# A change to a kernel

A Trainium2 kernel in raw Bass. Each change is traced through the code before it is run; then its result is given, and at the end why.

## The inputs

From the reference program:

~~~python
D_MODEL = 1024
BATCH = 1
SEQ = 1024
DEPTH = 2
CONV_WIDTH = D_MODEL // 2
CONV_HEADS = 8
CONV_K = 3
POOL_WIDTH = D_MODEL // 2
POOL_WINDOWS = (2, 4, 8, 16)
POOL_GROUPS = len(POOL_WINDOWS)
POOL_GROUP_DIM = POOL_WIDTH // POOL_GROUPS
MIX_WIDTH = CONV_WIDTH + POOL_WIDTH
IN_COLS = 4 * CONV_WIDTH + 2 * POOL_WIDTH
NORM_EPS = 1e-6
DEPTH_2 = 1
CHUNK = 64
Q_BLOCK = 128
GMLP_BLOCK = 128
A_GROUPS = 4
A_GDIM = 64
A_WIDTH = A_GROUPS * A_GDIM
B_HEADS = 4
B_QK_DIM = 64
B_V_DIM = 2 * B_QK_DIM
B_WIDTH = B_HEADS * B_V_DIM
C_HEADS = 4
C_HEAD_DIM = 64
C_WIDTH = C_HEADS * C_HEAD_DIM
IDX_HEADS = 8
IDX_DIM = 32
TOPK_MAX = 256
MIX_WIDTH_2 = A_WIDTH + B_WIDTH + C_WIDTH
FFN_HIDDEN = -(-8 * D_MODEL // (3 * 256)) * 256
OFF_A_U = 0
OFF_A_V = OFF_A_U + A_WIDTH
OFF_B_Q = OFF_A_V + A_WIDTH
OFF_B_K = OFF_B_Q + B_HEADS * 2 * B_QK_DIM
OFF_B_V = OFF_B_K + B_HEADS * 2 * B_QK_DIM
OFF_C_Q = OFF_B_V + B_WIDTH
OFF_C_K = OFF_C_Q + C_WIDTH
OFF_C_V = OFF_C_K + C_WIDTH
def setup_inputs(seed=0):
    out = dict(first_inputs(seed))
    for name, value in second_inputs(seed + 1).items():
        if name != "x":
            out[name + "_2"] = value
    return out
def setup_inputs(seed=0):
    import zlib
    import numpy as np
    out = dict(_drawn_inputs(seed))
    spreads = {}
    factors = {'gmlp_b_s_2': 3.404,
     'gmlp_ln_g_2': 7.49,
     'gmlp_ln_b_2': 37.571,
     'lam_q1_2': 4.993,
     'lam_k1_2': 3.666,
     'lam_k2_2': 3.278,
     'diff_subln_g_2': 5.303,
     'ln1_b_2': 2.675,
     'ln2_b_2': 2.84}
    for name, (base, spread) in spreads.items():
        noise = np.random.default_rng([zlib.crc32(name.encode()), seed]).standard_normal(out[name].shape)
        drawn = base * np.exp(spread * noise) if base else spread * noise
        out[name] = jnp.asarray(drawn.astype(out[name].dtype))
    for name, factor in factors.items():
        out[name] = (out[name] * factor).astype(out[name].dtype)
    return out
~~~

## The kernel

This version passes the check below. Parts that the changes do not touch are left out, as marked.

~~~python
import math
from contextlib import ExitStack, contextmanager
import concourse.bass as bass
from concourse import mybir
FP32 = mybir.dt.float32
FP32R = mybir.dt.float32r
INT32 = mybir.dt.int32
BF16 = mybir.dt.bfloat16
ALU = mybir.AluOpType
ACT = mybir.ActivationFunctionType
AX = mybir.AxisListType
P = 128
D = 1024
T = 1024
KT = D // P
TT = T // P
HALF = 512
LAYERS = 2
CW = D // 2
CB = CW // P
TAPS = 3
WINDOWS = (2, 4, 8, 16)
PAD = 8
# ... lines 24 to 94 left out
def bits_in_unit(n):
    at = sum(BITS_IN_V) + sum(k for n_, k in BITS_IN_UNIT.items() if n_ < n)
    return range(at, at + BITS_IN_UNIT.get(n, 0))
# ... lines 98 to 112 left out
        self.sem, self.base = sem, base
    def at(self, n):
        return self.sem, self.base + n
class Tally:
    def __init__(self, eng, sem, start=0):
        self.eng, self.sem, self.n, self.off = eng, sem, start, 0
# ... lines 119 to 138 left out
def build(nc, x, c, w_ada, b_ada, g_pre, w_in, w_conv, w_pool, pool_scale, w_out, g_post,
# ... lines 140 to 149 left out
    x_one = nc.dram_tensor("x_one", [P, KT, T], FP32).ap()
    w_ada_v = w_ada.rearrange("l (p t) n -> l p t n", t=KT)
    with ExitStack() as ctx:
# ... lines 153 to 172 left out
        mod = sb("mod", [P, LAYERS, 3 * KT])
        pre_gain = sb("pre_gain", [P, LAYERS, KT])
        post_gain = sb("post_gain", [P, LAYERS, KT])
# ... lines 176 to 192 left out
        with over() as t:
            xT = t("xT", [P, KT, T])
            yT = t("yT", [P, KT, T])
            u_buf = t("u_buf", [P, T])
            cu = t("cu", [P, TAPS - 1 + T])
            conv = t("conv", [P, T])
            gate_buf = t("gate_buf", [P, T])
            p_buf = t("p_buf", [P, PAD + T])
            win_a = t("win_a", [P, PAD + T])
            win_b = t("win_b", [P, PAD + T])
            gp_buf = t("gp_buf", [P, T])
            wpool_sb = t("wpool_sb", [P, LAYERS * len(WINDOWS), P])
# ... lines 205 to 207 left out
        with over() as t:
# ... lines 209 to 212 left out
            for n, w in enumerate((TAPS - 1 + T, T, T, PAD + T, PAD + T, PAD + T, T)):
# ... lines 214 to 299 left out
        late_piece, late_sum = [sq, sq_sum], sq_odd
        ada_sum, shift_sum = conv, u_buf
        scale_row, shift_row = cu[0:1, TAPS - 1:TAPS - 1 + T], p_buf[0:1, PAD:PAD + T]
        x_junk = [u_buf[:], gate_buf[:], gp_buf[:], sq[:], sq_odd[:], win_a[:, PAD:], win_b[:, PAD:], p_buf[:, PAD:]]
        bank = [ctx.enter_context(nc.psum_tensor(f"pair{i}", [P, T], FP32)) for i in range(4)]
# ... lines 305 to 324 left out
        o_copied, sq_ready, sq_added = sem("o_copied"), sem("sq_ready"), sem("sq_added")
# ... lines 326 to 329 left out
        late_used, late_col, late_taken = sem("late_used"), sem("late_col"), sem("late_taken")
# ... lines 331 to 339 left out
        ROW_G_PRE = ROW_B_ADA + LAYERS * 3 * KT
        ROW_G_POST = ROW_G_PRE + LAYERS * KT
        ROW_CONV = ROW_G_POST + LAYERS * KT
        ROW_PSCALE = ROW_CONV + LAYERS * TAPS * CB
        N_ROWS = ROW_PSCALE + LAYERS * CB
# ... lines 345 to 349 left out
        U_IDX = LAYERS * UL
# ... lines 351 to 360 left out
        SP_X, SP_MIX = 4 * LAYERS * KT, (4 * LAYERS + 2) * KT
# ... lines 362 to 383 left out
        x_stored, x_again = Again(c_loaded, 16), Again(lam_loaded, 16 * 4)
# ... lines 385 to 402 left out
        def half(a):
            return slice(a * HALF, (a + 1) * HALF)
        def x_square(k):
            return (u_buf, conv, gate_buf, cu[:, TAPS - 1:])[k // 2][:, half(k % 2)]
# ... lines 407 to 449 left out
        def p1_buf(p):
            return rstd2_diag[:, half(p % 2)]
        def down_weight(hi, a, n):
            if a < 2:
                return (early_hi if hi else early_lo)[:, a, 0:n]
            return (w_hi if hi else w_lo)[(U_DOWN + a) % 2][:, 0:n]
        def f_tile(hi, f):
            g = max(n for n in range(len(GROUPS)) if F_AT[n] <= f)
            k = f - F_AT[g]
            if g == 0:
                return (act_hi if hi else act_lo)[:, 2 * k:2 * k + 2, half(0)]
            a = ((f_hi, f_lo), (act_hi, act_lo))[1 - g % 2][0 if hi else 1]
            return a[:, k, :].rearrange("p (h t) -> p h t", h=2)
        def down_tiles(a):
            return GROUPS[a // KT]
        def u_blocks(l):
            return l * UL + P1_LOOP + 2
        def u_out(l):
            return u_blocks(l) + 2 * LP
        def last_of(l):
# ... lines 470 to 482 stand in the diff
        def b_slot(hi, g):
            n = SLOT_OF[g % BLOCKS]
            if n == 4:
                return (spare_hi if hi else spare_los[g // BLOCKS])[:]
            return (w_hi if hi else w_lo)[n // 2][:, KB * (n % 2):KB * (n % 2 + 1), :]
        def b_total(g):
            n, at = SLOT_OF[g % BLOCKS], KB * (1 - g // BLOCKS)
            return wpool_sb[:, at:at + KB, :] if n == 4 else w_total[:, KB * n:KB * (n + 1), :]
        def b_raw(row, part):
            return w_raw[row][:, KB * part:KB * (part + 1), :]
        def b_source(i):
            return ((0, 0), (1, 1), (0, 1))[i]
        def b_free(eng, p, i):
            g = MS * p + i
            n = g % BLOCKS
            if SLOT_BEFORE[n] is not None:
                eng.wait_ge(*b_done.at(g - n + SLOT_BEFORE[n] + 1))
            elif SLOT_OF[n] < 4:
                eng.wait_ge(unit_done, 2 + u_blocks(p // LP) - 1 + SLOT_OF[n] // 2)
        def b_landed(eng, p, row):
# ... lines 503 to 509 left out
        D_RAW = {d: d_halves(xT[:, 2 * n], xT[:, 2 * n + 1]) for n, d in enumerate((T4, T1, T2, T3))}
# ... lines 511 to 514 left out
        ROW1 = (cu[:, TAPS - 1:], p_buf[:, PAD:], gate_buf[:])
        ROW2 = (win_b[:, PAD:], gp_buf[:], cu[:, TAPS - 1:])
# ... lines 517 to 534 left out
        def _(sp):
# ... lines 536 to 550 left out
                sp.wait_ge(*b_lo.at(MS * p + 3))
            def load_blocks(p):
                for row, r in enumerate(PAIR_ROLES[kind_of(p)]):
                    l = p // LP
                    if p % LP:
                        blocks_used(p - 1)
                    else:
                        sp.wait_ge(hi_ready, 1 + u_blocks(l) + row)
                        sp.wait_ge(lo_ready, 1 + u_blocks(l) + row)
                    sp.dma_start(w_raw[row][:], w_in_of(l, turn_of(p) - CB * l, r)).then_inc(raw_loaded[row], 16)
            def load_late(l, m):
                s_, t = divmod(KT + m, KT)
                layer, third = divmod(ADA_EARLY + s_, 3)
                if m >= LATE_RING:
                    sp.wait_ge(late_used, KT + m - LATE_RING + 1)
                sp.wait_ge(y_conv, 1 + CB * (l + 1))
                sp.wait_ge(y_pool, 1 + CB * (l + 1))
                sp.dma_start(late_ring[m % LATE_RING], w_ada_v[layer, :, t, third * D:(third + 1) * D])\
                  .then_inc(late_ready(m)[0], 16)
            def load_out(l, n):
                if n < 2:
# ... lines 572 to 580 stand in the diff
                load(l * UL + P1_UNITS + n, n % 2, w_out_v[l, :, :, n % KT * P:(n % KT + 1) * P])
            for l in range(LAYERS):
                for q in range(P1_LOOP):
                    if l == 0 and q == 1:
                        for t in range(KT):
                            sp.wait_ge(x_tile[t], 16)
                            sp.dma_start(act_region[:, KT + t, :], w_ada_v[0, :, t, 0:D]).then_inc(shift_loaded[t], 16)
                    if l == 0 and q == 2:
                        sp.dma_start(wpool_sb[:, 0:CB, :], w_pool[0].rearrange("g c d -> c g d")).then_inc(small_loaded, 16)
                    load_in(l, l * UL + q, q % 2, 0, HALF_ORDER[q // P1_ROLES][q % P1_ROLES])
                for row, r in enumerate(PAIR_ROLES[0]):
                    load(u_blocks(l) - 2 + row, row, w_in_of(l, 1, r))
                for p in range(LP * l, LP * (l + 1)):
                    load_blocks(p)
                for n in range(2 * KT):
# ... lines 596 to 603 stand in the diff
                        sp.dma_start(vw_raw[:, 4 * s_:4 * s_ + 4, :],
                                     w_in_2v[:, 4 * s_:4 * s_ + 4, OFF_B_V:OFF_B_V + HALF]).then_inc(vw_loaded[s_], 16)
            sp.wait_ge(hi_ready, 1 + U_IDX)
            sp.wait_ge(lo_ready, 1 + U_IDX)
            sp.dma_start(w_raw[0][:, :, 0:IN_W - OFF_I_K], w_in_2v[:, :, OFF_I_K:IN_W])\
              .then_inc(raw_loaded[0], 16)
            load(U_IDX + 1, 1, w_in_2v[:, :, OFF_I_Q:OFF_I_Q + P])
            sp.wait_ge(x_even, KT // 2 * 2 * LAYERS)
            sp.wait_ge(x_odd, KT // 2 * 2 * LAYERS)
            sp.dma_start(x_mid[:, :, half(1)], xT[:, :, half(1)]).then_inc(x_kept, 16)
            load(U_IDX + 2, 0, w_in_2v[:, :, OFF_I_Q + P:OFF_I_K])
            def unit_load(n):
                u = U_PROJ + n
                sp.wait_ge(hi_ready, 1 + u)
                if n < 2:
                    sp.wait_ge(lo_ready, 1 + u)
                else:
                    sp.wait_ge(pool_lo, n - 1)
                src = w_in_2v[:, :, UNIT_COLS[n]:UNIT_COLS[n] + P] if n < N_UNITS else \
                    w_out_2v[:, :, (n - N_UNITS) % KT * P:((n - N_UNITS) % KT + 1) * P]
                sp.dma_start(w_raw[u % 2][:], src).then_inc(raw_loaded[u % 2], 16)
# ... lines 625 to 732 left out
        def _(pool):
# ... lines 734 to 740 left out
            own.did(g.memset(cu[:, 0:TAPS - 1], 0.0))
            for b in (p_buf, win_a, win_b):
                own.did(g.memset(b[:, 0:PAD], 0.0))
# ... lines 744 to 766 left out
                    .then_inc(late_loaded[n % 2], 16)
            pool.wait_ge(late_used, KT)
            def y_sum(l, a, ks):
                for k in ks:
                    pool.wait_ge(sq_ready, (2 * l + a) * KT + k + 1)
                    if k == 0:
                        pool.wait_ge(rstd_spread, 2 if l == 0 else 6)
                        i = g.tensor_copy(sq_sum[:, half(a)], sqs[0][:, half(a)])
                    else:
                        pool.wait_ge(sq_added, (2 * l + a) * (KT - 1) + k)
                        i = g.tensor_tensor(sq_sum[:, half(a)], sq_sum[:, half(a)], sqs[k % 2][:, half(a)], ALU.add)
                    i.then_inc(sq_added, 1)
            def x_odds(l, a, ks):
                for k in ks:
                    pool.wait_ge(y_scaled, (2 * l + a) * (KT // 2) + k // 2 + 1)
                    g.tensor_tensor(xT[:, k, half(a)], xT[:, k, half(a)], yT[:, k, half(a)], ALU.add).then_inc(x_odd, 1)
            for l in range(LAYERS):
                for n in range(KT - 2):
                    pool.wait_ge(s_hi, (4 * l + 2) * KT + n + 1)
                    k = Y_ORDER[n]
                    g.tensor_tensor(act_lo[:, k, half(0)], yT[:, k, half(0)], f32(act_hi[:, k, half(0)]), ALU.subtract)\
# ... lines 788 to 800 stand in the diff
                pool.wait_ge(hi_ready, 1 + u + 2)
                g.tensor_tensor(w_lo[u % 2][:], w_raw[u % 2][:], f32(w_hi[u % 2][:]), ALU.subtract)\
                    .then_inc(pool_lo, 1)
            for n in range(2):
                unit_lo(n)
            for s_ in range(2):
                pool.wait_ge(vw_hi_done, 3 + s_)
                g.tensor_tensor(vw_lo[:, 4 * s_:4 * s_ + 4, :], vw_raw[:, 4 * s_:4 * s_ + 4, :],
                                f32(vw_hi[:, 4 * s_:4 * s_ + 4, :]), ALU.subtract).then_inc(vw_lo_done, 1)
                unit_lo(2 + s_)
            pool.wait_ge(score_added, 4 * len(ROUNDS))
            g.iota(dist_bias[:], pattern=[[-1, T]], base=T - P, channel_multiplier=1,
                   allow_small_or_imprecise_dtypes=True).then_inc(dist_iota, 1)
            unit_lo(4)
            pool.wait_ge(dist_signed, 2)
            g.memset(dist_bias[0:CHUNK, T - CHUNK:T], MASKED).then_inc(dist_ready, 1)
            for n in range(5, N_UNITS):
                unit_lo(n)
            pool.wait_ge(c_taken, TT - 1)
            for n in range(N_UNITS, N_UNITS + 2):
# ... lines 821 to 842 left out
        def _(act):
# ... lines 844 to 892 left out
            def x_squares(a, ks):
                for k in ks:
                    x_updated(0, a, k)
                    A(x_square(k), xT[:, k, half(a)], ACT.Square).then_inc(xsq_ready, 1)
            def x_hi(a, ks):
                for k in ks:
                    x_updated(1, a, k)
                    A(act_hi[:, k, half(a)], xT[:, k, half(a)], ACT.Copy).then_inc(s_hi, 1)
# ... lines 901 to 908 left out
            def role(l, j, r, split=False):
                n = CB * l + j
                if r == 0:
                    act.wait_ge(c_used, 1 + n)
                    A(u_buf[:], bank[0][:], ACT.Copy).then_inc(u_copied, 1)
                if r == 3:
                    act.wait_ge(y_conv, 1 + n)
                    A(gate_buf[:], bank[3][:], ACT.Silu).then_inc(gate_done, 1)
                if r == 4:
# ... lines 918 to 921 left out
                    if split:
                        A(p_buf[:, PAD + HALF:], bank[0][:, half(1)], ACT.Copy).then_inc(p_copied, 1)
                    else:
                        A(p_buf[:, PAD:], bank[0][:], ACT.Copy).then_inc(p_copied, 1)
                if r == 5:
                    act.wait_ge(y_pool, 1 + n)
                    if split:
                        act.wait_ge(gp_half, 2 * l + 1)
                        A(gp_buf[:, half(0)], gp_buf[:, half(0)], ACT.Silu).then_inc(gp_half, 1)
                        A(gp_buf[:, half(1)], bank[1][:, half(1)], ACT.Silu).then_inc(gp_done, 1)
                    else:
                        A(gp_buf[:], bank[1][:], ACT.Silu).then_inc(gp_done, 1)
            def p_first(l):
                act.wait_ge(unit_done, 2 + l * UL + 1)
                act.wait_ge(pooled, 1 + CB * l)
                A(p_buf[:, PAD:PAD + HALF], bank[0][:, half(1)], ACT.Copy).then_inc(p_half, 1)
            def gp_first(l):
                act.wait_ge(unit_done, 2 + l * UL + 2)
                act.wait_ge(y_pool, 1 + CB * l)
                A(gp_buf[:, half(0)], bank[1][:, half(1)], ACT.Copy).then_inc(gp_half, 1)
            def diff_round(l, d, k):
# ... lines 943 to 951 left out
                b = {T2: mod[:, l, KB + k:KB + k + 1], T3: ln_b_diff[:, k:k + 1]}.get(d)
# ... lines 953 to 997 left out
            def gate_half(p):
                act.wait_ge(*row1_made.at(p + 1))
                A(gate_buf[:, half(1)], gate_buf[:, half(1)], ACT.Silu).then_inc(gate_done, 1)
            def gp_silu(p):
                act.wait_ge(*row2a_made.at(p + 1))
                act.wait_ge(*row2b_made.at(p + 1))
                A(gp_buf[:], gp_buf[:], ACT.Silu).then_inc(gp_done, 1)
# ... lines 1005 to 1058 left out
                        b_round(p + 1, 3)
                y1_hi(l, KT - 2)
                out1_hi(l, 1)
                y1_hi(l, KT - 1)
            for r, row in enumerate((scale_row, shift_row)):
                act.wait_ge(row_summed, r + 1)
                A(row, bank[(3, 1)[r]][0:1, :], ACT.Copy).then_inc(row_copied, 1)
                act.wait_ge(raw_loaded[r], 16)
                A(w_hi[r][:], w_raw[r][:], ACT.Copy).then_inc(hi_ready, 1)
                if r == 0:
                    act.wait_ge(par_ready, 2)
                    A(lam[:], lam[:], ACT.Exp).then_inc(lam_exp, 1)
            act.wait_ge(mod_ready, 1)
            in_hi(0, 0, range(KT))
            for l in range(LAYERS):
                base, out0 = l * UL, l * UL + P1_UNITS
                for q in range(P1_ROLES):
                    hi_at(base + q + 2)
                    if q == 0:
                        p_first(l)
                    if q == 1:
# ... lines 1080 to 1088 stand in the diff
                        x_squares(1, range(4 * (q - 1), 4 * q))
                    if l and q == 2:
                        act.dma_start(x_one[:, :, half(1)], xT[:, :, half(1)]).then_inc(x_stored.sem, 16)
                    if l and q == 3:
                        root(4, 1)
                    if l and q == 4:
                        in_hi(1, 1, range(3))
                    if l and q == 5:
                        in_hi(1, 1, range(3, KT))
                act.wait_ge(small_loaded, 16 * (l + 1))
                for q, r in enumerate(HALF_ORDER[1]):
                    hi_at(base + P1_ROLES + q + 2)
                    role(l, 0, r, split=True)
                block_turns(l)
                own.did(A(table[:], ones[:, 0:1], ACT.Sqrt))
                for d in range(KT):
                    hi_at(out0 + d + 2)
                    o_taken(l, 0, d)
                    if d < 2:
                        y_hi(l, 1, range(4 * d, 4 * d + 4))
                for d in range(KT):
# ... lines 1110 to 1115 left out
                    if l == 0 and d == 2:
                        act.dma_start(x_one[:, :, half(0)], xT[:, :, half(0)]).then_inc(x_stored.sem, 16)
# ... lines 1118 to 1123 left out
                    if l and d == 2:
                        act.dma_start(x_mid[:, :, half(0)], xT[:, :, half(0)]).then_inc(x_kept, 16)
# ... lines 1126 to 1469 left out
        def _(dve):
            v = nc.vector
            own = Tally(dve, dve_own)
            for s_ in (c_used, y_conv, pooled, y_pool, f_mul, late_taken):
                dve.sem_inc(s_, 1)
            dve.sem_inc(lo_ready, 2)
            for t in range(TT):
                dve.wait_ge(xT_done, t + 1)
                v.tensor_copy(xT[:, :, t * P:(t + 1) * P], bank[1 + t % 2][:].rearrange("p (k c) -> p k c", c=P))\
# ... lines 1479 to 1536 left out
            def pre(l):
                own.did(v.scalar_tensor_tensor(pre_gain[:, l], mod[:, l, KT:2 * KT], 1.0,
                                               params[:, ROW_G_PRE + l * KT:ROW_G_PRE + (l + 1) * KT],
                                               ALU.add, ALU.mult))
            def post(l):
                own.did(v.tensor_tensor(post_gain[:, l], mod[:, l, 2 * KT:3 * KT],
                                        params[:, ROW_G_POST + l * KT:ROW_G_POST + (l + 1) * KT], ALU.mult))
            pre(0)
            def late_pieces(j, ts):
                for t in ts:
                    dve.wait_ge(late_loaded[t % 2], j * (8 * KT) + 16 * (t // 2 + 1))
                    ada_add(late_sum, late_piece[t % 2][:], t, late_used)
                    dve.wait_ge(late_used, j * KT + t + 1)
            def late_add(m):
                s_, t = divmod(KT + m, KT)
                dve.wait_ge(*late_ready(m))
                ada_add(late_sums[s_], late_ring[m % LATE_RING], t, late_used)
                dve.wait_ge(late_used, KT + m + 1)
            def late_take(s_):
                dve.wait_ge(late_col, s_ + 2)
                at = (ADA_EARLY + s_) * KT
                v.tensor_tensor(mod_all[:, at:at + KT], late_columns[s_], params[:, ROW_B_ADA + at:ROW_B_ADA + at + KT],
                                ALU.add).then_inc(late_taken, 1)
                dve.wait_ge(late_taken, s_ + 2)
# ... lines 1561 to 1569 left out
            def in_scale(l, a, ks):
                dve.wait_ge(rstd_spread, 1 + a if l == 0 else (4, 6)[a])
                for k in ks:
                    v.scalar_tensor_tensor(yT[:, k, half(a)], xT[:, k, half(a)], pre_gain[:, l, k:k + 1],
# ... lines 1574 to 1584 left out
            def y_normed(l, a, ks):
                dve.wait_ge(rstd_spread, 2 + ((1, 3), (5, 6))[l][a])
                dve.wait_ge(o_copied, (2 * l + a + 1) * KT)
                for k in ks:
# ... lines 1589 to 1592 left out
                    else:
                        own.did(i)
                        v.tensor_tensor(xT[:, k, half(a)], xT[:, k, half(a)], yT[:, k, half(a)], ALU.add)\
                            .then_inc(x_even, 1)
            def x_lo(a, ks):
                for k in ks:
                    dve.wait_ge(s_hi, SP_X + a * KT + k + 1)
                    v.tensor_tensor(act_lo[:, k, half(a)], xT[:, k, half(a)], f32(act_hi[:, k, half(a)]), ALU.subtract)\
                        .then_inc(s_lo, 1)
            def role(l, j, r, between=None, step=None):
# ... lines 1603 to 1605 left out
                if r == 1 and step != 1:
                    dve.wait_ge(u_copied, n + 1)
                    v.tensor_tensor(cu[:, TAPS - 1:], bank[1][:], u_buf[:], ALU.mult).then_inc(c_used, 1)
                if r == 1 and step != 0:
                    dve.wait_ge(c_used, 1 + n + 1)
                    tap = ROW_CONV + l * TAPS * CB
                    own.did(v.tensor_scalar(conv[:], cu[:, 0:T], col(tap), None, ALU.mult))
                    for k in range(1, TAPS):
                        own.did(v.scalar_tensor_tensor(conv[:], cu[:, k:k + T], col(tap + k * CB), conv[:],
                                                       ALU.mult, ALU.add))
                if r == 2:
                    v.tensor_tensor(conv[:], bank[2][:], conv[:], ALU.mult).then_inc(b_used, 1)
                    dve.wait_ge(b_used, n + 1)
                if r == 3:
                    dve.wait_ge(gate_done, 1 + n + 1)
                    v.tensor_tensor(yT[:, bass.ds(j, 1), :].rearrange("p a t -> p (a t)"), conv[:], gate_buf[:],
                                    ALU.mult).then_inc(y_conv, 1)
                if r == 4:
                    dve.wait_ge(p_copied, 1 + n + 1)
                    own.did(v.tensor_tensor(win_a[:, PAD:], p_buf[:, PAD:], p_buf[:, PAD - 1:PAD - 1 + T], ALU.add))
                    src, dst = win_a, win_b
                    for k in range(len(WINDOWS) - 1):
                        s = 2 << k
                        own.did(v.scalar_tensor_tensor(dst[:, PAD:], src[:, PAD - s:PAD - s + T],
                                                       win_on[:, k, bass.ds(j, 1)], src[:, PAD:],
                                                       ALU.mult, ALU.add))
                        src, dst = dst, src
                        if between and k == 1:
                            between()
                    own.did(v.tensor_tensor(src[:, PAD:PAD + 16], src[:, PAD:PAD + 16],
                                            win_fix[:, bass.ds(j, 1), :].rearrange("p a t -> p (a t)"), ALU.mult))
                    v.scalar_tensor_tensor(win_a[:, PAD:], src[:, PAD:], win_inv[:, bass.ds(j, 1)], p_buf[:, PAD:],
                                           ALU.mult, ALU.subtract).then_inc(pooled, 1)
                    dve.wait_ge(pooled, 1 + n + 1)
                if r == 5:
                    dve.wait_ge(gp_done, 1 + n + 1)
                    dve.wait_ge(mixed, 1 + n + 1)
                    v.scalar_tensor_tensor(yT[:, bass.ds(CB + j, 1), :].rearrange("p a t -> p (a t)"), bank[2][:],
                                           col(ROW_PSCALE + l * CB), gp_buf[:], ALU.mult, ALU.mult)\
                        .then_inc(y_pool, 1)
                    if l == 0:
# ... lines 1647 to 1653 stand in the diff
                v.tensor_tensor(D_RAW[T2][k], y11, D_RAW[T1][k], ALU.subtract).then_inc(y_diff.sem, 1)
                dve.wait_ge(*y_diff.at(4 * (KB * l + k) + 2))
                v.tensor_tensor(D_RAW[T4][k], y10, D_RAW[T2][k], ALU.subtract).then_inc(y_diff.sem, 1)
                v.tensor_tensor(D_RAW[T3][k], y11, y01, ALU.subtract).then_inc(y_diff.sem, 1)
            def diff_low(l, d, k):
                dve.wait_ge(*y_diff_hi.at(d_count(l, d, k)))
                b = {T2: mod[:, l, KB + k:KB + k + 1], T3: ln_b_diff[:, k:k + 1]}.get(d)
                o, hi = D_LO[d][k], f32(D_HI[d][k])
                if b is None:
                    i = v.tensor_tensor(o, D_RAW[d][k], hi, ALU.subtract)
                else:
                    i = v.scalar_tensor_tensor(o, D_RAW[d][k], b, hi, ALU.add, ALU.subtract)
                i.then_inc(y_diff_lo.sem, 1)
            def b_sum(p, n):
                g = MS * p + 3 + n
                b_free(dve, p, 3 + n)
                if n:
                    dve.wait_ge(*b_summed.at(4 * p + n))
                else:
                    b_landed(dve, p, 0)
                    b_landed(dve, p, 1)
# ... lines 1675 to 1703 left out
            def stage(p, step):
                n, j, l, kind = turn_of(p), turn_of(p) % CB, p // LP, kind_of(p)
                if kind == 0:
                    tap = ROW_CONV + l * TAPS * CB + j
                    if step == 0:
# ... lines 1709 to 1711 left out
                        v.tensor_tensor(cu[:, TAPS - 1:], win_b[:, PAD:], cu[:, TAPS - 1:], ALU.mult).then_inc(c_used, 1)
                        dve.wait_ge(c_used, 1 + n + 1)
                        own.did(v.tensor_scalar(conv[:], cu[:, 0:T], params[:, tap:tap + 1], None, ALU.mult))
                    if step == 1:
                        for k in range(1, TAPS):
                            own.did(v.scalar_tensor_tensor(conv[:], cu[:, k:k + T], params[:, tap + k * CB:tap + k * CB + 1],
                                                           conv[:], ALU.mult, ALU.add))
                if kind == 1:
                    if step == 0:
                        dve.wait_ge(*row1_kept.at(p + 1))
                        dve.wait_ge(*row1_made.at(p + 1))
                        own.did(v.tensor_tensor(win_a[:, PAD:], p_buf[:, PAD:], p_buf[:, PAD - 1:PAD - 1 + T], ALU.add))
                    src, dst = ((win_a, win_b), (win_b, win_a))[step % 2]
                    for k in ((0,), (1, 2), ())[step]:
                        s = 2 << k
                        own.did(v.scalar_tensor_tensor(dst[:, PAD:], src[:, PAD - s:PAD - s + T],
                                                       win_on[:, k, j:j + 1], src[:, PAD:], ALU.mult, ALU.add))
                        src, dst = dst, src
                    if step == 2:
                        own.did(v.tensor_tensor(win_b[:, PAD:PAD + 16], win_b[:, PAD:PAD + 16], win_fix[:, j, :], ALU.mult))
                        v.scalar_tensor_tensor(win_a[:, PAD:], win_b[:, PAD:], win_inv[:, j:j + 1], p_buf[:, PAD:],
                                               ALU.mult, ALU.subtract).then_inc(pooled, 1)
                        dve.wait_ge(pooled, 1 + n + 1)
                if kind == 2:
                    if step == 0:
                        dve.wait_ge(*row2a_made.at(p + 1))
                        v.tensor_tensor(conv[:], cu[:, TAPS - 1:], conv[:], ALU.mult).then_inc(b_used, 1)
                    if step == 1:
                        dve.wait_ge(b_used, n + 1)
                        dve.wait_ge(gate_done, 1 + n + 1)
                        v.tensor_tensor(yT[:, j, :], conv[:], gate_buf[:], ALU.mult).then_inc(y_conv, 1)
# ... lines 1743 to 1747 left out
            def pool_out(p):
# ... lines 1749 to 1752 left out
                v.scalar_tensor_tensor(yT[:, CB + j, :], mix_bank(p)[:], params[:, at:at + 1], gp_buf[:],
# ... lines 1754 to 1818 left out
            lo_at(0)
            dve.wait_ge(ada_col, 2)
            own.did(v.tensor_tensor(mod_all[:, 0:KT], shift_cols, params[:, ROW_B_ADA:ROW_B_ADA + KT], ALU.add))
            dve.wait_ge(ada_col, 3)
            v.tensor_tensor(mod_all[:, 0:KT], mod_all[:, 0:KT], shift_row_cols, ALU.add).then_inc(mod_ready, 1)
            dve.wait_ge(mod_ready, 1)
            in_lo(0, 0, range(4))
            lo_at(1)
            in_lo(0, 0, range(4, KT))
            for l in range(LAYERS):
                base, out0 = l * UL, l * UL + P1_UNITS
                if l == 0:
                    for q in range(P1_ROLES):
                        lo_at(base + q + 2)
                        if q == 0:
                            in_scale(0, 1, range(KT))
                        if q in (1, 2):
                            in_lo(0, 1, range(4 * (q - 1), 4 * q))
                        if q >= 3:
                            late_pieces(0, range(2 * (q - 3), 2 * (q - 2)))
# ... lines 1839 to 1844 stand in the diff
                    lo_at(base + 4)
                    y_normed(0, 1, range(6, KT))
                    lo_at(base + 5)
                    rooted(4, 1)
                    in_scale(1, 1, range(2))
                    for k in range(2, KT):
                        in_lo(1, 1, range(k - 2, k - 1))
                        in_scale(1, 1, range(k, k + 1))
                        if k == 2:
                            lo_at(base + 6)
                        if k == 4:
                            lo_at(base + 7)
                    in_lo(1, 1, range(KT - 2, KT))
                dve.wait_ge(s_lo, (4 * l + 2) * KT)
                own.did(v.tensor_tensor(ln_b_diff[:], mod[:, l, KB:KT], mod[:, l, 0:KB], ALU.subtract))
                for q, r in enumerate((4, None, 1, 2, 3, 5)):
                    if l == 0 or q != 1:
                        lo_at(base + P1_ROLES + q + 2)
                    if r == 3:
                        y_diffs(l, 0)
                        dve.wait_ge(*y_diff.at(4 * KB * l + 4))
                    if r == 5:
                        y_diffs(l, 1)
                    role(l, 0, r, (lambda: lo_at(base + P1_ROLES + 3)) if l and q == 0 else None)
                    if l == 0 and r is None:
                        late_pieces(0, range(6, KT))
                block_turns(l)
                if l == 0:
# ... lines 1873 to 1905 stand in the diff
                            in_lo(1, 0, range(4))
                        if d == 6:
                            in_lo(1, 0, range(4, KT))
                    else:
                        if d in (2, 3):
                            x_lo(0, range(4 * (d - 2), 4 * (d - 1)))
                        if d in (5, 6):
                            s_ = d - 5
                            dve.wait_ge(vw_hi_done, 1 + s_)
# ... lines 1915 to 1920 stand in the diff
                    x_lo(1, range(k - 2, k - 1))
            x_lo(1, range(KT - 2, KT))
            dve.wait_ge(lam_exp, 1)
            own.did(v.tensor_tensor(lam[:, 0:1], lam[:, 1:2], lam[:, 0:1], ALU.subtract))
            own.did(v.tensor_scalar(lam[:, 0:1], lam[:, 0:1], LAM_INIT, None, ALU.subtract))
            own.did(v.tensor_scalar(sub_gain[:], params2[:, ROW2_SUB:N_ROWS2], 1.0 - LAM_INIT, None, ALU.mult))
            own.did(v.memset(bit_val[:], 1))
            own.did(v.tensor_tensor(bit_val[:, 0:BITS], bit_val[:, 0:BITS], bit_no[:, 0:BITS],
                                    ALU.logical_shift_left))
            lo_next(U_IDX, 0, 2, 0)
            dve.wait_ge(iwT_done, 1)
            v.tensor_scalar(index_w[:], bank[3][:, 0:TT * 64].rearrange("p (t c) -> p t c", c=64)[:, :, ID:ID + IH],
                            (IH * ID) ** -0.5, None, ALU.mult).then_inc(iw_ready, 1)
            dve.wait_ge(iw_ready, 1)
            m = 0
            for n, (i, a, w, hh) in enumerate(ROUNDS):
                sc = score[:, sel_at(i) + a:sel_at(i) + a + w]
                for g in range(4):
                    dve.wait_ge(relu_done, m + 1)
                    h = 4 * hh + g
# ... lines 1941 to 2464 left out
        def _(pe):
# ... lines 2466 to 2600 left out
                    if 2 < k < kt - 1:
                        row(1, k - 3)
                for k in range(kt - 4, kt):
                    row(1, k)
            def split_at(n, k, low):
                if low:
                    pe.wait_ge(s_lo, n + k + 1)
                else:
                    pe.wait_ge(s_hi, n + k + 1)
            def mixing(l, j):
                n = CB * l + j
                pe.wait_ge(pooled, 1 + n + 1)
                pe.wait_ge(b_used, n + 1)
                pe.wait_ge(wpool_ready, n + 1)
                for h in range(2):
                    i = mm(bank[2][:, h * HALF:(h + 1) * HALF], wpool_now,
                           win_a[:, PAD + h * HALF:PAD + (h + 1) * HALF], start=True, stop=True)
                i.then_inc(mixed, 1)
                if l == 0:
                    pe.wait_ge(late_used, (j + 1) * KT)
                    pe.wait_ge(gate_done, 1 + n + 1)
                    columns(late_sum, bank[3]).then_inc(late_col, 1)
            def y_stat(l, a, chain):
                pe.wait_ge(sq_added, (2 * l + a + 1) * (KT - 1))
                token_cols(sq_sum, bank[3], a, True, False)
                pe.wait_ge(sq_ready, (2 * l + a + 1) * KT)
                token_cols(sqs[1], bank[3], a, False, True).then_inc(stat_done, 1)
            def late_row(s_):
                pe.wait_ge(late_used, (s_ + 1) * KT)
                columns(late_sums[s_], late_columns[s_]).then_inc(late_col, 1)
            def x_stat(a, k0):
                for k in (k0, k0 + 1):
                    pe.wait_ge(xsq_ready, a * KT + k + 1)
                    for t in range(TT // 2):
                        i = mm(bank[3][:, a * HALF + t:a * HALF + t + 1], x_square(k)[:, t * P:(t + 1) * P], ones[:, 0:1],
                               start=k == 0 and t == 0, stop=k == KT - 1 and t == TT // 2 - 1)
                if k == KT - 1:
                    i.then_inc(stat_done, 1)
            def in_product(p, i):
                g = MS * p + i
                pe.wait_ge(*b_hi.at(g + 1))
                pe.wait_ge(*b_lo.at(g + 1))
                l = p // LP
                first = 1 + CB * l + 1
                if p % LP == 0:
                    if i == 0:
                        pe.wait_ge(y_pool, first)
                    if i == 1:
                        pe.wait_ge(gate_done, first)
                        pe.wait_ge(late_taken, 2)
# ... lines 2651 to 2685 left out
            def block_mixing(p):
# ... lines 2687 to 2689 left out
                for h in range(2):
                    i_ = mm(mix_bank(p)[:, half(h)], wpool_now, win_a[:, PAD + h * HALF:PAD + (h + 1) * HALF],
# ... lines 2692 to 2730 left out
            for l in range(LAYERS):
# ... lines 2732 to 2758 left out
                                      second=lambda: pe.wait_ge(gp_half, 2 * l + 1))
                        continue
                    if r == 4:
                        pe.wait_ge(p_half, l + 1)
                    if r == 1:
                        pe.wait_ge(gp_half, 2 * l + 1)
                    if r == 0:
                        pe.wait_ge(p_copied, 1 + CB * l + 1)
                    if r == 5:
                        pe.wait_ge(c_used, 1 + CB * l + 1)
                    half_product(base + P1_ROLES + q, r % SPLIT, 1,
                                 (lambda k, low: split_at((4 * l + 1) * KT, k, low)) if q == 0 else None)
                mixing(l, 0)
                block_turns(l)
                pe.wait_ge(p_copied, 1 + CB * l + CB)
                for d in range(KT):
                    if d == 1:
                        pe.wait_ge(gp_done, 1 + CB * l + CB)
                    if d >= 2:
                        pe.wait_ge(o_copied, 2 * l * KT + d - 1)
                    if d < 2:
# ... lines 2780 to 2793 stand in the diff
                    chain_spread = None
                    if d == 1:
                        chain_spread = lambda: spread(0, 3 if l == 0 else 7)
                    if l == 0 and d in (3, 4):
                        chain_spread = (lambda: x_stat(0, 2)) if d == 3 else (lambda: x_stat(0, 6))
# ... lines 2799 to 2806 stand in the diff
                        spread(0, 4)
            def v_chunk(n, between=(), middle=None):
                g, t = divmod(n, TT)
                o = bank[g][:, half(t % 2)]
                if n < 2:
                    pe.wait_ge(o_copied, 4 * KT - 1)
                else:
                    pe.wait_ge(vc_copied, n - 1 if n <= TT + 1 else TT + 2 * (n - 1 - TT))
                for k in range(KT):
                    if n == 0:
                        split_at(SP_X, k, False)
                    if t == 0 and k % 4 == 0:
                        pe.wait_ge(vw_hi_done, 2 * g + k // 4 + 1)
                        pe.wait_ge(vw_lo_done, 2 * g + k // 4 + 1)
                    if middle and k == KT // 2:
                        middle()
                    for c_, (x_, w) in enumerate(((act_hi, vw_hi), (act_hi, vw_lo), (act_lo, vw_hi))):
                        if n == 0 and c_ == 2:
                            split_at(SP_X, k, True)
                        i_ = mm(o, x_[:, k, t * P:(t + 1) * P], w[:, k, :], start=(k == 0 and c_ == 0),
                                stop=(k == KT - 1 and c_ == 2))
# ... lines 2828 to 2868 left out
            pe.wait_ge(y_scaled, 2 * LAYERS * (KT // 2))
# ... lines 2870 to 3173 left out
~~~

## The check

Each version is built for the chip and then run in the instruction-level simulator with its race detector on. The run must end, and the outputs must be finite and agree with the reference within bounds. A version can fail by a data race, a semaphore race, a deadlock, NaN or inf, wrong values, a read of memory that it has not written, or a refusal by the build. The simulator fills memory that was never written with NaN and refuses most reads of bytes that still belong to an earlier tile. The race detector takes semaphore waits and drains, with what follows from them, as order. Queue order serves between TensorE's matmuls and transposes, except in the row-tile case below; on another engine it does not order a compute instruction's write after an earlier compute instruction's read, whatever the distance. It also counts as data races, when nothing orders them, two engines on one PSUM bank and 32-partition quadrant, reads included; two matmuls from different row tiles of one tiling mode into one bank and quadrant; and two Pool instructions in which different Q7 cores both read or both write the same 16 partitions, the cores being counted from each operand's start partition. A wait on an engine's compute instruction covers its earlier compute instructions. Most reads of SBUF or PSUM bytes last written under another tensor's name are refused, padding included.

## Change 1, to the kernel above

~~~diff
--- before.py
+++ after.py
@@ -470,13 +470,13 @@
             return LP * (l + 1) - 1
         LATE = 3 * KT
         LATE_RING = 6
-        LATE_AT = ({1: (0,), 2: (1, 2, 3), 3: (4, 5, 6), 4: (7, 8, 9), 5: (10, 11, 12), 6: (13, 14, 15)},
-                   {d: (15 + d,) if d < KT - 1 else (22, 23) for d in range(1, KT)})
-        LATE_LOAD = ({3: (0, 1, 2, 3), 5: (4, 5, 6), 6: (7, 8, 9), 7: (10, 11, 12), 8: (13, 14, 15)},
-                     {3: (16, 17), 4: (18, 19), 5: (20,), 6: (21,), 7: (22,), 8: (23,)})
+        LATE_AT = ({1: (0, 1), 2: (2, 3), 3: (4, 5), 4: (6, 7), 5: (8, 9), 6: (10, 11), 7: (12, 13), KT + 2: (14, 15)},
+                   {1: (16, 17), 2: (18,), 3: (19, 20), 4: (21,), 5: (22, 23)})
+        LATE_LOAD = ({2: (0, 1), 3: (2, 3), 4: (4, 5), 6: (6, 7), 7: (8, 9), 8: (10, 11), 9: (12, 13), 10: (14, 15)},
+                     {3: (16, 17), 4: (18, 19), 5: (20, 21), 6: (22,), 7: (23,)})
         late_ring = [win_a[:, PAD:], win_b[:, PAD:], p_buf[:, PAD:], u_buf[:], conv[:], gate_buf[:]]
         late_sums = [late_sum, gp_buf, cu[:, TAPS - 1:], gp_buf]
-        late_columns = [bank[3][:, 0:KT], bank[3][:, 0:KT], bank[2][:, 0:KT], bank[3][:, 0:KT]]
+        late_columns = [bank[3][:, a * HALF:a * HALF + KT] for a in (0, 0, 1, 1)]
         def late_ready(m):
             return x_tile[m % LATE_RING], 16 * (3 + m // LATE_RING)
         Y_ORDER = (0, 1, 2, 4, 5, 6, 7, 3)
@@ -572,9 +572,10 @@
                     blocks_used(last_of(l))
                     sp.dma_start(w_raw[n][:], w_out_v[l, :, :, n * P:(n + 1) * P]).then_inc(raw_loaded[n], 16)
                     return
-                if n == 2:
+                if n in (KT, KT + 3):
+                    a = half(n // (KT + 1))
                     sp.wait_ge(*b_done.at(MS * last_of(l) + 5))
-                    sp.dma_start(xT[:], x_one).then_inc(x_again.sem, 16)
+                    sp.dma_start(xT[:, :, a], x_one[:, :, a]).then_inc(x_again.sem, 16)
                 if l == 0 and n == KT:
                     sp.wait_ge(*b_done.at(BLOCKS))
                     sp.dma_start(wpool_sb[:, CB:, :], w_pool[1].rearrange("g c d -> c g d")).then_inc(small_loaded, 16)
@@ -596,8 +597,8 @@
                     load_out(l, n)
                     for m in LATE_LOAD[l].get(n, ()):
                         load_late(l, m)
-                    if l == LAYERS - 1 and n in (KT + 1, KT + 3):
-                        s_ = (n - KT - 1) // 2
+                    if l == LAYERS - 1 and n in (KT + 2, KT + 3):
+                        s_ = n - KT - 2
                         sp.wait_ge(late_col, 5)
                         sp.wait_ge(y_conv, 1 + CB * LAYERS)
                         sp.wait_ge(y_pool, 1 + CB * LAYERS)
@@ -788,13 +789,14 @@
                      .then_inc(s_lo, 1)
                 y_sum(l, 0, range(KT - 1))
                 y_sum(l, 1, range(1))
-                pool.wait_ge(*x_again.at(16 * (l + 1)))
+                pool.wait_ge(*x_again.at(16 * (2 * l + 1)))
                 x_odds(l, 0, (1,))
                 y_sum(l, 1, range(1, 2))
                 x_odds(l, 0, (3, 5))
                 y_sum(l, 1, range(2, 3))
                 x_odds(l, 0, (7,))
                 y_sum(l, 1, range(3, KT - 1))
+                pool.wait_ge(*x_again.at(16 * (2 * l + 2)))
                 x_odds(l, 1, range(1, KT, 2))
             def unit_lo(n):
                 u = U_PROJ + n
@@ -1080,9 +1082,9 @@
                         gp_first(l)
                     if l == 0 and q in (1, 2):
                         in_hi(0, 1, range(4 * (q - 1), 4 * q))
-                    if l == 0 and q == 3:
+                    if l == 0 and q < KT // 2:
                         act.wait_ge(xT_ready, TT)
-                        act.dma_start(x_one, xT[:]).then_inc(x_stored.sem, 16)
+                        act.dma_start(x_one[:, 2 * q:2 * q + 2, :], xT[:, 2 * q:2 * q + 2, :]).then_inc(x_stored.sem, 16)
                     if l and q == 0:
                         root(3, 1)
                     if l and q in (1, 2):
@@ -1647,7 +1649,7 @@
                         late_take(0)
             def y_diffs(l, k):
                 if k == 0:
-                    dve.wait_ge(*x_stored.at((16, 48)[l]))
+                    dve.wait_ge(*x_stored.at((64, 96)[l]))
                 y00, y01, y10, y11 = (yT[:, KB * n + k, half(a)] for n in range(2) for a in range(2))
                 v.tensor_tensor(D_RAW[T1][k], y01, y00, ALU.subtract).then_inc(y_diff.sem, 1)
                 dve.wait_ge(*y_diff.at(4 * (KB * l + k) + 1))
@@ -1839,6 +1841,7 @@
                 else:
                     lo_at(base + 2)
                     rooted(3, 1)
+                    dve.wait_ge(*x_again.at(32))
                     y_normed(0, 1, range(2))
                     lo_at(base + 3)
                     y_normed(0, 1, range(2, 6))
@@ -1873,33 +1876,34 @@
                     dve.wait_ge(late_taken, 2)
                     post(0)
                 for d in range(KT):
+                    if l == 0 and d == KT - 1:
+                        late_take(1)
                     lo_at(out0 + d + 2)
                     if d < 2:
                         y_lo(l, 1, range(4 * d, 4 * d + 4))
                     for m in LATE_AT[l].get(d, ()):
                         late_add(m)
-                    if l == 0 and d == KT - 1:
-                        late_take(1)
                 for d in range(KT):
+                    if l and d == 0:
+                        late_take(3)
+                        post(1)
                     lo_at(out0 + KT + d + 2)
                     if d == 0:
-                        late_take(2 + l)
-                        if l == 0:
-                            pre(1)
-                        else:
-                            post(1)
-                    if d == 0:
                         rooted(1 if l == 0 else 5, 0)
-                        dve.wait_ge(*x_again.at(16 * (l + 1)))
+                        dve.wait_ge(*x_again.at(16 * (2 * l + 1)))
                         y_normed(l, 0, range(2))
                     if d == 1:
                         y_normed(l, 0, range(2, 6))
                     if d == 2:
                         y_normed(l, 0, range(6, KT))
+                    for m in LATE_AT[l].get(KT + d, ()):
+                        late_add(m)
                     if l == 0:
                         if d == 3:
                             rooted(2, 0)
                         if d == 4:
+                            late_take(2)
+                            pre(1)
                             in_scale(1, 0, range(6))
                         if d == 5:
                             in_scale(1, 0, range(6, KT))
@@ -1915,6 +1919,7 @@
                             v.tensor_tensor(vw_lo[:, 4 * s_:4 * s_ + 4, :], vw_raw[:, 4 * s_:4 * s_ + 4, :],
                                             f32(vw_hi[:, 4 * s_:4 * s_ + 4, :]), ALU.subtract).then_inc(vw_lo_done, 1)
             rooted(6, 1)
+            dve.wait_ge(*x_again.at(64))
             for k in range(KT):
                 y_normed(1, 1, range(k, k + 1))
                 if k >= 2:
@@ -2780,14 +2785,13 @@
                         if d == 1:
                             out1_pair(l)
                         continue
-                    if l == 0 and d == KT - 1:
+                    if l == 0 and d == KT - 2:
                         late_row(1)
                     half_product(out0 + d, d % 2, 0, (lambda k, low: split_at((4 * l + 2) * KT, k, low)) if d == 0 else None)
                 pe.wait_ge(y_pool, 1 + CB * l + CB)
                 pe.wait_ge(gate_done, 1 + CB * l + CB)
-                if l == 0:
-                    pe.wait_ge(late_taken, 3)
-                late_row(2 + l)
+                if l:
+                    late_row(3)
                 for d in range(KT):
                     if d >= 2:
                         pe.wait_ge(o_copied, (2 * l + 1) * KT + d - 1)
@@ -2799,8 +2803,9 @@
                     half_product(out0 + KT + d, d % 2, 1, (lambda k, low: split_at((4 * l + 3) * KT, k, low)) if d == 0 else None,
                                  between=chain_spread)
                     if d == 0:
-                        pe.wait_ge(late_taken, 4 + l)
                         y_stat(l, 0, 1)
+                    if l == 0 and d == 3:
+                        late_row(2)
                     if l == 0 and d in (2, 3):
                         x_stat(0, 4 * (d - 2))
                     if l == 0 and d == 4:
~~~

### Trace

1. The diff, in order.
 - LATE_AT and LATE_LOAD move late pieces m = 0..23. Pieces 14 and 15 are now loaded at n=10 and added at layer 0, d=KT+2.
 - late_columns use bank[3] columns 0:8, 0:8, 512:520, 512:520.
 - load_out splits the xT reload into two half DMAs at n=8 and n=11, both on x_again.
 - The vw_raw loads move to n=KT+2 and KT+3.
 - Pool waits x_again 16(2l+1) and 16(2l+2).
 - ACT stores x_one in four pieces at q=0..3, and y_diffs waits x_stored 64/96.
 - DVE gains x_again waits at 32 and 64. late_take and pre/post move.
 - PE late_row(1) moves to d=6, late_row(2) to after d=3 of the second loop, and the late_taken waits go.

2. x_stored. Layer 0 gives 4×16 = 64, the half(0) store at d==2 gives 80, and the layer 1 half(1) store gives 96. `dve.wait_ge(*x_stored.at((64, 96)[l]))` asks for 64. Could the fifth store help to meet it? It reads updated xT, which is much later than y_diffs(0, 0), so no. 96 is the full total. The four slices 2q:2q+2 cover k=0..7. This closes.

3. Reload indices. `half(n // (KT + 1))` gives 8//9=0 and 11//9=1, so both halves are covered. The half(0) store to x_one at l=0, d==2 cannot touch the half(1) that the second reload still reads. The addresses are sound.

4. Reload counts, layer 0. DMA A (n=8) takes x_again to 16 and DMA B (n=11) to 32. DVE waits 16 before y_normed(0, 0), and Pool waits 16 before x_odds. Can B's increments help to meet that 16? This needs whatever orders B's issue after A's completion or after those waits.
 - B's own wait is `b_done.at(MS * last_of(l) + 5)`, the same one as A's, already met.
 - SP's earlier work is the load of unit out0+10. The body of load is left out. The printed unit_load and load_blocks wait for the previous user of the raw slot, here unit out0+8. DVE converts out0+8 at first-loop d=6 (`lo_at(out0 + d + 2)`) and ACT likewise. Both precede the DVE x_again wait, which follows lo_at(out0+10).
 - load_late(14) and (15) at n=10 wait late_used 17 and 18, which are pieces 8 and 9, added at first-loop d=5. y_conv and y_pool are older.
 No printed line on SP waits x_again or anything after it.

5. Does queue order help? The Trainium skill's page "DMA: Bandwidth & Descriptors" says that two DMAs in flight sharing one semaphore can pass a wait before the first has landed, because the later one's early engine completions fill the count, and that completion is not FIFO per issuing engine. So `x_again.at(16)` could be met by a mixture of A and B if both were in flight. B may be issued once unit out0+8 is converted, while DVE reaches its wait only after lo_at(out0+10). B's increment may therefore be live at that wait. Before the change there was one reload per layer, and its wait came long before the next layer's reload. Layer 1 repeats the pattern at 48 and 64. The suspicion stands.

6. The waits at 32 (DVE, layer 1) and 64 are totals of everything issued by then. The third reload is at layer 1, n=8, behind layer 1's b_done, so the 32 is safe.

7. Late pieces 14 and 15. Slots are 14%6=2 (p_buf) and 15%6=3 (u_buf). They are added at second-loop d=2, after y_normed(0, 0, range(6, KT)). x_square(0) and x_square(1) write u_buf. x_squares waits only x_updated and then writes. The exact trip is left out, but PE runs x_stat(0, 0) after d=2, so these squares belong before that. x_even for k=0 comes at DVE d=0, before late_add(15). Nothing printed puts ACT's write of u_buf after the DMA of piece 15 or after DVE's read of it. This is a second fault, a data race.

8. late_sums[2] is cu, and x_square(6), (7) are cu too. x_stat(0, 6) runs inside the d=4 product, so ACT writes those squares before unit d=4 is done. late_row(2) reads cu after the d=3 product, and late_add(15) writes cu after x_even for k=6. x_squares waits neither late_used 24 nor late_col. The same kind of race appears here.

9. late_row(1) at PE d=6 waits late_used 16, that is piece 7, added at d=4. Product d=6 needs lo of out0+6, made at DVE d=4. late_take(1) at d=7 waits late_col 3, already on its way. No cycle forms.

10. late_row(2) waits late_used 24, piece 15 at DVE d=KT+2. DVE gets there through lo_at(out0+12), whose slot needs unit out0+10, before late_row(2) on PE. late_take(2) at d=4 waits late_col 4 after lo_at(out0+14), whose slot needs unit out0+12, which follows late_row(2). No deadlock. p_first in layer 1 writes p_buf after a unit_done that follows late_row(2), hence after piece 14.

11. bank[3] columns 512:520 lie in another 2 KiB bank than x_stat(0, ·) in half 0. late_row(3) precedes layer 1's second loop, and late_take(3) reads after late_col. No clash shows in the printed lines.

12. Weighing. The counts in step 4 are unordered on every schedule and concern a wait at second-loop d=0, with both reloads on one semaphore. The u_buf and cu races of steps 7 and 8 come later, at the squares, and rest partly on left-out ACT lines. A semaphore race on x_again should be met first, with a data race as the next candidate.

Verdict before the run: it fails with a semaphore race (chance of passing: 8 in 100).

### Result

The version failed with a data race.

~~~text
PsumBankConflict: PSUM bank conflict (core 0): PE WRITE(pair3) and the earlier DVE READ(pair3) both use PSUM bank 6, partitions 0-31, and nothing orders them: the earlier instruction is DVE instruction #330 and engine PE is only synchronized with DVE instructions through #327.
Prior Instruction I-5393 : DVE TensorTensor wait:S[late_col]>=3 out=[dt.float32@mod_set+24:[[48, 128], [1, 8]]] in=[dt.float32@pair3_set:[[1024, 128], [1, 8]], dt.float32@params_wpool_set+24:[[256, 128], [1, 8]]] op=AluOpType.add  update:S[late_taken]++1
Current Instruction I-11003 :  PE Matmult wait:S[sq_added]>=7 out=[dt.float32@pair3_set:[[1024, 128], [1, 1]]] in=[dt.float32@ones_set:[[128, 128], [1, 1]], dt.float32@sq_sum_set:[[1024, 128], [1, 128]]] start_tensor_calc=True stop_tensor_calc=False tile_size=(128, 128) tile_position=(0, 0) 
~~~

## Trying a fix

The DVE TensorTensor (late_col>=3, late_taken++) is late_take(1), reading bank[3] columns 0:8. The PE Matmult (sq_added>=7) is y_stat(0, 0, 1), writing that bank 6. late_take(1) precedes only lo_at(out0+9), whereas y_stat follows product out0+8. With `pe.wait_ge(late_taken, 4 + l)` gone too, deleting `pe.wait_ge(late_taken, 3)` therefore lost the order. PE needs that wait before its second loop. The same loss of order occurs elsewhere. Pieces 14, 15 and late_row(2) overlap the squares in u_buf and cu (steps 7, 8). Adding the pieces at d=7 and putting late_row(2) before the loop places both before rstd_spread, hence before every x_updated. In case reload B can count towards the wait for reload A (steps 4, 5), SP is made to wait for A before issuing B.

~~~diff
--- before.py
+++ after.py
@@ -471,5 +471,5 @@
         LATE = 3 * KT
         LATE_RING = 6
-        LATE_AT = ({1: (0, 1), 2: (2, 3), 3: (4, 5), 4: (6, 7), 5: (8, 9), 6: (10, 11), 7: (12, 13), KT + 2: (14, 15)},
+        LATE_AT = ({1: (0, 1), 2: (2, 3), 3: (4, 5), 4: (6, 7), 5: (8, 9), 6: (10, 11), 7: (12, 13, 14, 15)},
                    {1: (16, 17), 2: (18,), 3: (19, 20), 4: (21,), 5: (22, 23)})
         LATE_LOAD = ({2: (0, 1), 3: (2, 3), 4: (4, 5), 6: (6, 7), 7: (8, 9), 8: (10, 11), 9: (12, 13), 10: (14, 15)},
@@ -576,4 +576,6 @@
                     a = half(n // (KT + 1))
                     sp.wait_ge(*b_done.at(MS * last_of(l) + 5))
+                    if n == KT + 3:
+                        sp.wait_ge(*x_again.at(16 * (2 * l + 1)))
                     sp.dma_start(xT[:, :, a], x_one[:, :, a]).then_inc(x_again.sem, 16)
                 if l == 0 and n == KT:
@@ -2791,6 +2793,7 @@
                 pe.wait_ge(y_pool, 1 + CB * l + CB)
                 pe.wait_ge(gate_done, 1 + CB * l + CB)
-                if l:
-                    late_row(3)
+                if l == 0:
+                    pe.wait_ge(late_taken, 3)
+                late_row(2 + l)
                 for d in range(KT):
                     if d >= 2:
@@ -2805,6 +2808,4 @@
                     if d == 0:
                         y_stat(l, 0, 1)
-                    if l == 0 and d == 3:
-                        late_row(2)
                     if l == 0 and d in (2, 3):
                         x_stat(0, 4 * (d - 2))
~~~

late_taken 3 follows the bank 6 read, and PE then writes. Pieces 14 and 15 are loaded at n=10, behind the likely wait for out0+8, which DVE converts at d=6, so adding them at d=7 should not block. late_row(2) uses bank 7, after gate_done. SP's wait for reload A needs only that DMA. The risk is a left-out load wait that closes a cycle, or another hidden race in the moved loads. Chance of passing: 76 in 100.

The patched version passed the check.

The pass confirms that the bank 6 conflict is gone and that no cycle forms; the patched version was not run on a chip. The order is real, so this cures the fault. It gives up second-loop placement of pieces 14 and 15 and the later `late_row(2)`. "precedes only lo_at(out0+9)" is false: later `lo_at` calls follow too. "PE needs that wait before its second loop" is also false: with pieces 14 and 15 added after `late_take(1)`, the wait for `late_used` 24 in `late_row(2)` already puts PE after the bank 6 read. The squares and SP hunks are unproven, and the first leans on left-out lines.

## Why change 1 failed

The change deletes `pe.wait_ge(late_taken, 3)` before `late_row(2 + l)` and `pe.wait_ge(late_taken, 4 + l)` before `y_stat`. In the earlier kernel either of them put layer 0's first statistics after DVE's read of the same bank.

The rule that decides the case is that two engines on one PSUM bank and 32-partition quadrant need an order between them, whichever columns they touch. It stands in the check and on the Trainium skill's page "PSUM — Partial Sum Buffer".

A chip would be harmed if the two met: a collision gives error 1004 and wrong data, and an early write replaces column 0 before it is read.

The trace in hindsight. Step 11 failed: "No clash shows in the printed lines." It compared bank[3] only with `x_stat(0, ·)`, `late_row(3)` and `late_take(3)`, and never set `y_stat(l, 0, 1)` against `late_take(1)`. Step 1 had listed that "the late_taken waits go", but steps 9 and 10 tested the moved calls for deadlock, and step 10 the order on `p_buf`, and neither asked what the deleted waits had ordered. Asking which DVE reads those waits covered leads to first-loop d=7, one `lo_at` too late for PE.

Steps 4 and 5 raised a suspicion about the `x_again` counts, and step 12 turned it into "unordered on every schedule" and a predicted semaphore race. No run reports one, and the first run stopped at a data race, so the kind of failure in the verdict was wrong and its certainty unsupported. The patched version adds a wait on SP there, which keeps to the skill page's warning on shared DMA semaphores.

Steps 7 and 8 named likely races on `u_buf` and `cu`, which no run reports either. Step 12 looked for a data race only there, while the reported one comes earlier, after the product of second-loop d=0. The patched version moves pieces 14 and 15 and `late_row(2)` ahead of the squares.

To carry over. When a change deletes a cross-engine wait, list the PSUM accesses of the other engine that it covered and every later access by the waiting engine to the same bank and quadrant, and show for each pair which remaining order puts the later access after the earlier one.
